# A change to a kernel

A Trainium2 kernel in raw Bass. Each change is traced through the code before it is run; then its result is given, and at the end why.

## The inputs

From the reference program:

~~~python
D_MODEL = 1024
BATCH = 1
SEQ = 256
DEPTH = 2
N_MIXERS = 2
N_POOL_LAYERS = (DEPTH + 1) // 2
N_MOBA_LAYERS = DEPTH // 2
POOL_WINDOWS = (2, 4, 8, 16)
N_POOL_GROUPS = len(POOL_WINDOWS)
POOL_GROUP = D_MODEL // N_POOL_GROUPS
HEAD_DIM = 64
N_HEADS = D_MODEL // HEAD_DIM
MOBA_BLOCK = 256
MOBA_TOPK = 3
Q_CHUNK = 128
NUM_BUCKETS = 32
MAX_DISTANCE = 1024
D_FF = 4 * D_MODEL
EPS = 1e-6
DEPTH_2 = 1
D_CONV = 1024
CONV_K = 31
D_RNN = 1280
LRU_HEADS = 16
LRU_BLOCK = D_RNN // LRU_HEADS
LRU_CONV_K = 4
LRU_C = 8.0
D_FF_2 = ((int(math.ceil(8 * D_MODEL / 3)) + 255) // 256) * 256
IN_SPLITS = (2 * D_CONV, D_RNN, D_RNN, D_MODEL, D_MODEL)
D_IN = sum(IN_SPLITS)
_drawn_inputs = setup_inputs
def setup_inputs(seed=0):
    out = dict(first_inputs(seed))
    for name, value in second_inputs(seed + 1).items():
        if name != "x":
            out[name + "_2"] = value
    return out
def setup_inputs(seed=0):
    import zlib
    import numpy as np
    out = dict(_drawn_inputs(seed))
    spreads = {}
    factors = {'norm_mix': 7.384,
     'norm_mlp': 3.835,
     'pool_scale': 3.608,
     'norm1_g_2': 4.959,
     'b_in_2': 3.388,
     'conv_dw_b_2': 12.495,
     'conv_ln_g_2': 142.965,
     'conv_ln_b_2': 132.477,
     'conv_b_out_2': 92.867,
     'lru_conv_b_2': 12.586,
     'lru_ba_2': 55.546,
     'lru_bx_2': 46.045,
     'norm2_g_2': 17.816,
     'norm_f_g_2': 23.239}
    for name, (base, spread) in spreads.items():
        noise = np.random.default_rng([zlib.crc32(name.encode()), seed]).standard_normal(out[name].shape)
        drawn = base * np.exp(spread * noise) if base else spread * noise
        out[name] = __import__('jax').numpy.asarray(drawn.astype(out[name].dtype))
    for name, factor in factors.items():
        out[name] = (out[name] * factor).astype(out[name].dtype)
    return out
~~~

## The kernel

This version passes the check below. Parts that the changes do not touch are left out, as marked.

~~~python
from contextlib import ExitStack, contextmanager
import math
import numpy as np
import concourse.bass as bass
from concourse import mybir
ALU = mybir.AluOpType
ACT = mybir.ActivationFunctionType
AX = mybir.AxisListType
F32 = mybir.dt.float32
F32R = mybir.dt.float32r
P = 128
SEQ = 256
D = 1024
DC = D // P
FFC = 4 * D // P
RC = 1280 // P
F2C = 2816 // P
HEADS, HD = 16, 64
EPS = 1e-6
WINDOWS = (2, 4, 8, 16)
TAPS, RTAPS = 31, 4
UT = 8
PAIR = 2 * UT * P
RAW = 4
HL = 4
LINE, HALF = 128, 16
ROW = 288
HI_LEAD = 4
LO_LEAD = 3
PHASES = [("pool", 2, 8), ("up0", 32, 32), ("down0", 32, 8), ("qkv", 24, 24), ("o", 8, 8),
# ... lines 31 to 37 stand in the diff
def _phases():
    units = tiles = by_vector = by_scalar = turned = 0
    for name, u, t in PHASES:
        U0[name], B0[name], T0[name], A0[name] = units, tiles + turned, by_vector, by_scalar
        if name == "glu":
            B0[name], turned = tiles + 2, 2
            NATIVE.update(range(units + GLU_SPLIT, units + u))
        if name in WHOLE:
            NATIVE.update(range(units, units + u))
        units, tiles = units + u, tiles + t
        if name in ACT_READS:
            by_scalar += t
        else:
            by_vector += GLU_SPLIT if name == "glu" else t
    return units
N_UNITS = _phases()
N_PAIRS = N_UNITS // 2
def slot_user(u):
    return max(n for n in range(u) if n not in NATIVE and n % HL == u % HL)
def splits(u):
    return u + 1 - sum(n <= u for n in NATIVE)
# ... lines 59 to 71 left out
W2_DONE = {11: (0, 1), 12: (2, 3)}
W2_DONE.update({min(LAST_UNIT[m] + 1, 21): (m,) for m in range(4, 8)})
VEC = {}
def _columns():
    at = 0
    for name, k in (("c", DC), ("b_mod", 96), ("norm_mix", 16), ("norm_mlp", 16), ("pool_scale", 8),
                    ("norm_final", 8), ("norm1", 8), ("norm2", 8), ("norm_f", 8), ("b_in", 52),
                    ("dw_w", TAPS * DC), ("dw_b", DC), ("ln_g", DC), ("ln_b", DC), ("cb", DC),
                    ("rw", RTAPS * RC), ("rb", RC), ("ba", RC), ("bx", RC), ("lam", RC)):
        VEC[name] = at
        at += k
    return at
NVEC = _columns()
def gate_tiles():
    return [sorted({r // P for h in range(m * P // 80, (m * P + P - 1) // 80 + 1)
                    for r in range(80 * h, 80 * h + 80)}) for m in range(RC)]
def gate_stream():
    out = []
    for m, ks in enumerate(gate_tiles()):
        for which in range(2):
            out += [(m, which, k, k == ks[0], k == ks[-1]) for k in ks]
# ... lines 93 to 106 stand in the diff
           for n in range(len(GATES))]
GATE_DONE = [GATE_AT[n][0] for n, g in enumerate(GATES) if g[4]]
ROWS = 4
SLOTS = 5
BATCHES = [((SC1, SH1, G1), g) for g in range(4)] + [((SC2, SH2), g) for g in range(4)]
HEAD = len(BATCHES)
BATCHES += [(48 + 8 * G1, None), (48 + 8 * SC2, None)]
ROW_COUNT = [ROWS if g is None else len(kinds) for kinds, g in BATCHES]
MOD_AT = {("up0", 20): HEAD, ("up0", 28): HEAD + 1}
COLS_AT = {("up0", 22): HEAD, ("up0", 30): HEAD + 1}
def rows_before(b):
    return sum(ROW_COUNT[:b])
def rows_of(b):
    kinds, g = BATCHES[b]
    return [(kinds, p) for p in range(ROWS)] if g is None else [(8 * kind, g) for kind in kinds]
DOTS = [(48 + 8 * SH2, p) for p in range(4)]\
    + [(base, p) for p in range(4) for base in (8 * G2, 48 + 8 * SC1, 48 + 8 * SH1)]\
    + [(48 + 8 * G2, p) for p in range(4)]
DOTS_AT = {("up0", 9 + 3 * d): d for d in range(4)}
DOTS_AT.update({("down0", 8 * p + at): 4 + 3 * p + n for p in range(4) for n, at in enumerate((1, 2, 5))})
# ... lines 127 to 134 left out
def build(nc, weights, w_mod, w_dots, c_row, x_in, vectors, rel_bias, buckets, inv_count, identity, out):
    scratch = nc.dram_tensor("bias_by_distance", [HEADS, 384], F32, kind="Internal").ap()
    with ExitStack() as ctx:
        def sb(name, shape, dt=F32, where=ctx):
            return where.enter_context(nc.sbuf_tensor(name, shape, dt))
        def sem(name):
            return ctx.enter_context(nc.semaphore(name))
# ... lines 142 to 154 left out
        vec = sb("vec", [P, NVEC])
# ... lines 156 to 209 left out
            half_line("o", part)
            o_hi = sb("o_hi", [P, DC, SEQ], F32R, part)
            o_lo = sb("o_lo", [P, DC, SEQ], F32R, part)
        first.close()
        with ExitStack() as part:
            RXW = SEQ + RTAPS - 1
            UW = SEQ + TAPS - 1
            rx = sb("rx", [P, RC, RXW], F32, part)
            with ExitStack() as inner:
                half_line("act", inner)
                act_hi = sb("act_hi", [P, RC, SEQ], F32R, inner)
                act_lo = sb("act_lo", [P, RC, SEQ], F32R, inner)
            a2 = sb("a2", [P, RC, SEQ], F32, part)
            sb("behind_a2", [P, RC * SEQ + 2 * HALF], F32, part)
            u = sb("u", [P, DC, UW], F32, part)
            y = sb("y", [P, DC, SEQ], F32, part)
            grg = sb("grg", [P, RC, SEQ], F32, part)
            rt = sb("rt", [P, RC, SEQ], F32, part)
            ig = sb("ig", [P, RC, SEQ], F32, part)
            av = sb("av", [P, RC, SEQ], F32, part)
            sga = sb("sga", [P, DC, SEQ], F32, part)
            h32 = sga
            sgb = sb("sgb", [P, DC, SEQ], F32, part)
        with ExitStack() as part:
            half_line("f", part)
            f_hi = sb("f_hi", [P, F2C, SEQ], F32R, part)
            f_lo = sb("f_lo", [P, F2C, SEQ], F32R, part)
            yout = sb("yout", [P, DC, SEQ], F32, part)
        four = [ctx.enter_context(nc.psum_tensor(f"bank{b}", [P, 512], F32)) for b in range(4)]
# ... lines 239 to 244 stand in the diff
        lo_done = sem("lo_done")
        pe_units = sem("pe_units")
        tile_read = sem("tile_read")
        mod_in = [sem(f"mod_in{k}") for k in range(SLOTS)]
        mod_rows = sem("mod_rows")
        pick_done = sem("pick_done")
        c_row_in, c_row_act = sem("c_row_in"), sem("c_row_act")
        mod_dots = sem("mod_dots")
        mod_copied = sem("mod_copied")
        mod_cols = sem("mod_cols")
        mod_read = sem("mod_read")
        x_in_s, vec_in, small_in, inv_in = sem("x_in_s"), sem("vec_in"), sem("small_in"), sem("inv_in")
        consts = sem("consts")
        pads = sem("pads")
        c_act = sem("c_act")
        x_sq = sem("x_sq")
        dve = sem("dve_chain")
        stat_in = sem("stat_in")
        stat_mm = sem("stat_mm")
        var_done = sem("var_done")
# ... lines 265 to 283 left out
        qkv_done = sem("qkv_done")
        score_done = sem("score_done")
        logit_done = sem("logit_done")
        max_done = sem("max_done")
        neg_done = sem("neg_done")
        exp_done = sem("exp_done")
        prob_done = sem("prob_done")
        pt_done = sem("pt_done")
        pt_copied = sem("pt_copied")
        vt_done = sem("vt_done")
        vt_copied = sem("vt_copied")
        pv_done = sem("pv_done")
        o_hi_done = sem("o_hi_done")
        o_lo_done = sem("o_lo_done")
        z_done = sem("z_done")
        xb_done = sem("xb_done")
        act_hi_done = sem("act_hi_done")
        act_lo_done = sem("act_lo_done")
        h32_done = sem("h32_done")
        h32_moved = sem("h32_moved")
        rtap_done = sem("rtap_done")
# ... lines 305 to 310 stand in the diff
        mult_done = sem("mult_done")
        hb_done = sem("hb_done")
        ln_sq, ln_silu, ln_hi, ln_lo = sem("ln_sq"), sem("ln_silu"), sem("ln_hi"), sem("ln_lo")
        ln_c, ln_n = sem("ln_c"), sem("ln_n")
        m_done = sem("m_done")
        f_silu, f_prod, f_hi_done, f_lo_done = sem("f_silu"), sem("f_prod"), sem("f_hi_done"), sem("f_lo_done")
        y_scaled, yout_done, stored = sem("y_scaled"), sem("yout_done"), sem("stored")
        def col(name, k, n=1):
            return vec[:, VEC[name] + k:VEC[name] + k + n]
        def loop_units(eng, name, step, end=None):
            n = PHASES[[p[0] for p in PHASES].index(name)][1] if end is None else end
            full = n // 8
            if full > 1:
                with eng.Fori(0, full) as i:
                    for j in range(8):
                        step(i, j)
                tail = range(8 * full, n)
            else:
                tail = range(n)
            for v in tail:
                step(v // 8, v % 8)
        def out_bank(name, v):
            if name in ("down0", "down1"):
                return banks[v % 2]
            if name == "qkv":
                return banks[(v + 2) % 3]
            if name == "w2":
                return banks[(v + 2) % 4 if v < 4 else v]
            if name == "up0" and v in (4, 5, 6):
                return (banks[5], banks[7], banks[4])[v - 4]
            if name == "lru" and 4 <= v < 7:
                return (banks[4], banks[5], banks[7])[v - 4]
            return banks[(B0[name] + v) % 4]
        def freed(name, v):
            v -= 4
            if v < 0:
                at = [p[0] for p in PHASES].index(name) - 1
                name = PHASES[at][0]
                v += PHASES[at][2]
            if name == "glu" and v >= GLU_SPLIT:
                return u_done, v // 2 + 1
            if name in ACT_READS:
                return act_read, A0[name] + v + 1
# ... lines 354 to 359 stand in the diff
            step, count = t.ap[0]
            return bass.AP(t.tensor, t.offset + P - 1, [[step, count], [P, 2], [-1, P]])
        block = ctx.enter_context(nc.Block())
        @block.sync
        def _(sp):
            sp.dma_start(x[:], x_in).then_inc(x_in_s, 16)
            sp.dma_start(vec[:], vectors).then_inc(vec_in, 16)
            def piece(q):
                (kind, n), s = PIECES[q], q % SLOTS
                if q >= SLOTS:
                    before, m = PIECES[q - SLOTS]
                    if before == "rows":
                        sp.wait_ge(mod_rows, m + 1)
                    else:
                        sp.wait_ge(mod_dots, 2 * m + 2)
                src = w_mod if kind == "rows" else w_dots
                sp.dma_start(mod_raw[:, s, :], src[one(n)].rearrange("a p n -> p (a n)")).then_inc(mod_in[s], 16)
            def pair(p, s, base=0):
                if not isinstance(p, int):
                    sp.wait_ge(lo_done, 2 * (p - RAW) + 2 - base)
# ... lines 380 to 393 left out
            pair(0, 0)
            for b in (2, 3, 4):
                pieces(b)
            pair(1, 1)
# ... lines 398 to 400 left out
            pair(2, 2)
            pieces(6)
            pieces(7)
            def pair_and_pieces(p):
                pair(p, p % RAW)
# ... lines 406 to 430 left out
            loops = (U0["glu"] // 2 - p0) // RAW
            with sp.Fori(0, loops) as i:
                for s in range(RAW):
                    pair(4 * i + p0 + s, (p0 + s) % RAW)
            p1 = p0 + RAW * loops
            p0 = N_PAIRS - (N_PAIRS - (max(NATIVE) + 1) // 2 - RAW) // RAW * RAW
            for p in range(p1, p0):
                pair(p, p % RAW)
            with sp.Fori(0, (N_PAIRS - p0) // RAW) as i:
                for s in range(RAW):
                    pair(4 * i + p0 + s, (p0 + s) % RAW, len(NATIVE))
            for n in range(DC // 2):
                sp.wait_ge(yout_done, n + 1)
                sp.dma_start(out[2 * n * P:2 * (n + 1) * P, :].rearrange("(a p) n -> p a n", a=2), yout[:, 2 * n:2 * n + 2, :]).then_inc(stored, 16)
            sp.wait_ge(stored, 16 * (DC // 2))
        @block.gpsimd
        def _(pool):
            nc.gpsimd.memset(cz[:], 0.0).then_inc(consts, 1)
            nc.gpsimd.memset(ones[:], 1.0).then_inc(consts, 1)
            nc.gpsimd.memset(rstd[:, SEQ:SEQ + 2], 1.0).then_inc(consts, 1)
            pool.wait_ge(consts, 3)
            nc.gpsimd.memset(rbx[32:33, :], -1e30).then_inc(consts, 1)
            pool.wait_ge(consts, 4)
            for t in (h_pad, s2, s4, s8):
                nc.gpsimd.memset(t[:, :, 0:16], 0.0).then_inc(consts, 1)
# ... lines 456 to 461 stand in the diff
                by_high(dst, slot, s, r_hi, r_lo, start, w)
                return by_low(dst, slot, s, r_hi, stop, w)
            def by_high(dst, slot, s, r_hi, r_lo, start, w=(w_hi, w_lo)):
                hi = w[0][:, slot, s * P:(s + 1) * P]
                pe.matmul(dst, hi, r_hi, start=start, stop=False, skip_group_check=True)
                pe.matmul(dst, hi, r_lo, start=False, stop=False, skip_group_check=True)
            def by_low(dst, slot, s, r_hi, stop, w=(w_hi, w_lo)):
                lo = w[1][:, slot, s * P:(s + 1) * P]
                return pe.matmul(dst, lo, r_hi, start=False, stop=stop, skip_group_check=True)
            def high_ready(name, i, j):
                pe.wait_ge(hi_done, count_of(name, i, j))
            def low_ready(name, i, j):
                pe.wait_ge(lo_done, count_of(name, i, j))
            def unit_ready(name, i, j):
                high_ready(name, i, j)
                low_ready(name, i, j)
            def row(b, r):
                if r == 0 and b == 1:
                    pe.wait_ge(var_done, 1)
                elif r == 0 and b:
# ... lines 482 to 507 left out
            def stats(ready, src, at=0, dst=stat_bank):
                pe.wait_ge(*ready)
                pe.matmul(dst[:, at:at + SEQ], ones[:], src[:], start=True, stop=True).then_inc(stat_mm, 1)
# ... lines 511 to 541 left out
            pe.matmul(banks[0][0:HEADS, 0:384], rbx[:], bkt[:], start=True, stop=True).then_inc(bias_mm, 1)
# ... lines 543 to 578 left out
            def bank_free(name, i, j):
# ... lines 580 to 583 left out
                elif name in ("rx", "conv", "mix") or name == "glu" and 8 * i + j >= 4:
# ... lines 585 to 587 left out
            def first_two(name, r_hi, r_lo, n, ready, between=None):
                early_chunks = DC - 2
                for part in (range(0, early_chunks), range(early_chunks, DC)):
                    if part[0] and between is not None:
                        between()
                    for j in range(2):
                        dst, slot = out_bank(name, j), (U0[name] + j) % HL
# ... lines 595 to 597 left out
                        for k in part:
                            if j == 0:
                                pe.wait_ge(ready[0], ready[1] + k + 1)
                            by_high(dst[:, 0:n], slot, k, r_hi[:, k, 0:n], r_lo[:, k, 0:n], k == 0)
                        if part[0] == 0:
                            low_ready(name, 0, j)
                        for k in part:
                            mm = by_low(dst[:, 0:n], slot, k, r_hi[:, k, 0:n], k == DC - 1)
                        if part[-1] == DC - 1:
                            mm.then_inc(pe_units, 1)
            def whole(name, i, j, r_hi, r_lo, n):
                high_ready(name, i, j)
                bank_free(name, i, j)
                dst = out_bank(name, 8 * i + j if name in ("up0", "qkv") else j)
                for k in range(DC):
                    by_high(dst[:, 0:n], (U0[name] + j) % HL, k, r_hi[:, k, 0:n], r_lo[:, k, 0:n], k == 0)
                low_ready(name, i, j)
                for k in range(DC):
                    mm = by_low(dst[:, 0:n], (U0[name] + j) % HL, k, r_hi[:, k, 0:n], k == DC - 1)
                mm.then_inc(pe_units, 1)
            def down(name, i, j):
                high_ready(name, i, j)
                base = 0 if name == "down0" else 32
                dst = out_bank(name, j // 4)
                if j % 4 == 0:
                    pe.wait_ge(tile_read, 2 * i + (T0[name] + j // 4 - (1 if not isinstance(i, int) or i or j else 3)))
                for s in range(UT):
# ... lines 625 to 627 left out
                    by_high(dst[:, 0:SEQ], (U0[name] + j) % HL, s, hid_hi[:, k, :], hid_lo[:, k, :], k == 0)
                low_ready(name, i, j)
                for s in range(UT):
                    k = 8 * (j % 4) + s
                    mm = by_low(dst[:, 0:SEQ], (U0[name] + j) % HL, s, hid_hi[:, k, :], k == FFC - 1)
# ... lines 633 to 691 left out
            def weigh(a):
# ... lines 693 to 695 left out
                for e in range(2):
                    dst = o_bank[64 * e:64 * e + 64, :]
                    pe.matmul(dst[:, 0:256], vtok[:, a % 2, 64 * e:64 * e + 64], pT[:, e, 0:256], start=True, stop=False,
                              skip_group_check=True)
                    mm = pe.matmul(dst[:, 128:256], vtok[:, a % 2, 128 + 64 * e:192 + 64 * e], pT[:, e, 256:384],
# ... lines 701 to 743 left out
            def native(name, v, src):
# ... lines 745 to 748 left out
                for k in range(DC):
                    if name == "glu" and v == GLU_SPLIT:
# ... lines 751 to 757 left out
            first_two("glu", xg_hi, xg_lo, SEQ, (xg_lo_done, 24), glu_sums)
            for v in range(2, 16):
                if v < GLU_SPLIT:
                    whole("glu", v // 8, v % 8, xg_hi, xg_lo, SEQ)
                else:
                    native("glu", v, h32)
# ... lines 764 to 781 left out
            for name in ("gb", "ga"):
# ... lines 783 to 834 left out
            for v in range(11, 22):
                high_ready("w2", 0, v)
                for s in range(UT):
                    m, k = LAST_TILES[UT * (v - 11) + s]
                    by_high(banks[m][:, 0:SEQ], (U0["w2"] + v) % HL, s, f_hi[:, k, :], f_lo[:, k, :], k == 0)
                low_ready("w2", 0, v)
                for s in range(UT):
                    m, k = LAST_TILES[UT * (v - 11) + s]
                    mm = by_low(banks[m][:, 0:SEQ], (U0["w2"] + v) % HL, s, f_hi[:, k, :], k == F2C - 1)
                mm.then_inc(pe_units, 1)
            stats((acc_done, 53), acc, dst=banks[0])
        @block.scalar
        def _(act):
# ... lines 848 to 878 left out
            act.activation(cz[:, :, 31:32], vec[:, VEC["c"]:VEC["c"] + DC].rearrange("p (c a) -> p c a", a=1),
                           ACT.Silu).then_inc(c_act, 1)
            act.activation(sp[:, 0, :], col("lam", 0, RC), ACT.Abs).then_inc(c_act, 1)
            act.wait_ge(c_act, 2)
            act.activation(sp[:, 1, :], sp[:, 0, :], ACT.Exp, scale=-1.0).then_inc(c_act, 1)
            root(1)
            def modulated(g, b):
                act.wait_ge(xr_done, g + 1)
                act.wait_ge(gain_done, b + 1)
                for m in (2 * g, 2 * g + 1):
                    act.activation(h_pad[:, m, 16:], h_pad[:, m, 16:], ACT.Identity, bias=modv[:, 8 * SH1 + m:8 * SH1 + m + 1],
                                   scale=gain[:, 0, m:m + 1]).then_inc(h_done, 1)
            def high_square(g, b):
                act.wait_ge(gain_done, b + 1)
                for m in (2 * g, 2 * g + 1):
                    act.wait_ge(tile_read, m + 1)
                    act.activation(xg_hi[:, m, 0:SEQ], x[:, m, :], ACT.Copy, scale=gain[:, 1, m:m + 1]).then_inc(xg_hi_done, 1)
# ... lines 896 to 922 left out
            def res_square(name, n, i, j, gains, m_end=None):
# ... lines 924 to 927 left out
                if gains is not None:
                    act.activation(chunk(xg_hi, m), chunk(x, m), ACT.Copy, scale=gains(m)).then_inc(xg_hi_done, 1)
                if name == "down1":
                    act.activation(sq[:, 0, :], chunk(x, m), ACT.Square)
                    act.activation(sq[:, 1, :], chunk(x, m), ACT.Square, scale=col_at("norm_final", m)).then_inc(sq_done, 1)
                else:
                    act.activation(sq[:, j % 2, :], chunk(x, m), ACT.Square).then_inc(sq_done, 1)
            def col_at(name, m):
                return vec[:, bass.ds(m + VEC[name], 1)] if not isinstance(m, int) else col(name, m)
            def gain_at(n):
                return lambda m: gain[:, n, one(m)]
            def up(name, i, j):
                act.wait_ge(tile_read, 8 * i + (T0[name] + j + 1))
                base = 0 if name == "up0" else 32
                act.activation(ub[:, j % 2, :], ab[:, j % 2, 0:SEQ], ACT.Relu, bias=ab[:, j % 2, SEQ:SEQ + 1]).then_inc(relu_done, 1)
# ... lines 943 to 974 left out
            def exps(a):
                act.wait_ge(neg_done, a + 1)
                for e in range(2):
                    act.activation(prob[:, e, 0:128], logit[:, e, 0:128], ACT.Exp, bias=smx[:, e, 2:3], accum_out=smx[:, e, 4:5])
                    act.activation(prob[:, e, 128:384], logit[:, e, 128:384], ACT.Exp, bias=smx[:, e, 3:4],
# ... lines 980 to 988 left out
            def projected(j, part):
# ... lines 990 to 996 left out
                act.activation(reverse(qT[:, j % 2, :]) if part == 0 else (kT, vT)[part - 1][:, j % 2, :],
                               ab[:, v % 2, 0:SEQ].rearrange("p (b n) -> p b n", b=2) if part == 0 else ab[:, v % 2, 0:SEQ], ACT.Identity,
                               bias=ab[:, v % 2, SEQ:SEQ + 1]).then_inc(qkv_done, 1)
# ... lines 1000 to 1012 left out
                if a >= 1:
                    o_high(a - 1)
                if j < DC:
                    projected(j, 2)
            copy_pt(DC - 1, 0)
            copy_pt(DC - 1, 1)
            o_high(DC - 1)
            act.wait_ge(gain_done, HEAD + 5)
            for j in range(8):
                res_square("o", 2, 0, j, gain_at(3))
                split("o", 0, j)
            up_phase("up1", 4)
            loop_units(act, "down1", lambda i, j: down("down1", i, j, 3, lambda m: gain1[:, one(m)]))
            def activate(name, n, k, dst, func, b):
                act.wait_ge(tile_read, T0[name] + n + 1)
                act.activation(dst, ab[:, n % 2, 0:SEQ], func, bias=col("b_in", b)).then_inc(z_done, 1)
            def activate_psum(name, n, dst, func, b):
                act.wait_ge(pe_units, U0[name] + n + 1)
                act.activation(dst, out_bank(name, n)[:, 0:SEQ], func, bias=col("b_in", b)).then_inc(act_read, 1)
            def xb_high(m):
                act.wait_ge(xb_done, m + 1)
# ... lines 1034 to 1040 stand in the diff
                act.wait_ge(z_done, 8 + m + 1)
                act.activation(newt[:, m % 2, :], rx[:, m, 0:SEQ], ACT.Identity, bias=col("rb", m), scale=col("rw", m)).then_inc(rtap_done, 1)
            for v in range(16):
                m = v // 2
                if v == 0:
                    root(5)
                if v == 8:
                    root(6)
                if v == 1:
                    act.wait_ge(pads, 2)
                if v % 2 == 1:
                    if m >= 2:
                        act.wait_ge(u_done, m - 1)
                    if v < GLU_SPLIT:
                        act.wait_ge(tile_read, T0["glu"] + v + 1)
                        src = ab[:, 1, 0:SEQ]
                    else:
                        act.wait_ge(pe_units, U0["glu"] + v + 1)
                        src = out_bank("glu", v)[:, 0:SEQ]
                    act.activation(sq[:, m % 2, :], src, ACT.Sigmoid, bias=col("b_in", v)).then_inc(z_done, 1)
                elif m >= 1:
                    first_tap(m - 1)
                split("glu", v // 8, v % 8)
            for v in range(10):
                activate("rx", v, v, rx[:, v, RTAPS - 1:], ACT.Identity, 16 + v)
# ... lines 1066 to 1084 left out
            for v in range(GATE_UNITS):
                while g < 20 and GATE_DONE[g] == v:
                    m, which = g // 2, g % 2
                    act.wait_ge(pe_units, U0["gates"] + v + 1)
                    act.activation((rt, ig)[which][:, m, :], out_bank("gates", g)[:, 0:SEQ], ACT.Sigmoid,
                                   bias=col(("ba", "bx")[which], m)).then_inc(act_read, 1)
# ... lines 1091 to 1093 left out
            for m in range(RC):
                act.activation(av[:, m, :], rt[:, m, :], ACT.Exp, scale=sp[:, 6, m:m + 1]).then_inc(decay_done, 1)
            for m in range(RC):
                act.activation(rt[:, m, :], rt[:, m, :], ACT.Tanh, scale=sp[:, 7, m:m + 1]).then_inc(decay_done, 1)
            for v in range(8):
                activate_psum("gb", v, sgb[:, v, :], ACT.Sigmoid, 44 + v)
# ... lines 1100 to 1105 left out
                split("gb", 0, v)
            for v in range(8):
                activate_psum("ga", v, sga[:, v, :], ACT.Sigmoid, 36 + v)
            def ln_activate(m):
                act.activation(y[:, m, :], y[:, m, :], ACT.Silu, bias=col("ln_b", m), scale=col("ln_g", m)).then_inc(ln_silu, 1)
# ... lines 1111 to 1127 left out
            for m in range(8):
                res_square("mix", 4, 0, m, lambda m: col("norm2", m))
# ... lines 1130 to 1145 left out
            for v in range(22):
                for m in W2_DONE.get(v, ()):
                    res_square("w2", 5, 0, m, None)
                    act.activation(yout[:, m, :], x[:, m, :], ACT.Copy, scale=col("norm_f", m)).then_inc(y_scaled, 1)
# ... lines 1150 to 1152 left out
        def _(ve):
# ... lines 1154 to 1166 left out
            def rsqrt(n, dst, first=True):
# ... lines 1168 to 1170 left out
                link(ve.scalar_tensor_tensor(dst, newt[:, 0, :], 1.5, newt[:, 1, :], ALU.add, ALU.mult))
            def variance(n, nv, src):
                ve.wait_ge(stat_mm, n)
                ve.tensor_scalar(var[:], src[:, 0:SEQ], 1.0 / D, EPS, ALU.mult, ALU.add).then_inc(var_done, 1)
            def norm(n, nv, dst, src=stat_bank):
                variance(n, nv, src)
                rsqrt(nv, dst)
            def over_chunks(t):
                return t.rearrange("p c t -> p t c")
            def mod_group(b):
# ... lines 1181 to 1188 left out
                ve.tensor_tensor(of(modv), src, of(vec, VEC["b_mod"]), ALU.add).then_inc(mod_read, 1)
# ... lines 1190 to 1195 left out
            def dots(d):
# ... lines 1197 to 1201 left out
                for half in range(2):
                    w = mod_raw[:, n % SLOTS, half * D:(half + 1) * D]
                    ve.tensor_tensor_reduce(w, w, c_all[:], 1.0, col("b_mod", at + half), ALU.mult, ALU.add,
                                            accum_out=modv[:, at + half:at + half + 1]).then_inc(mod_dots, 1)
                ve.wait_ge(mod_dots, 2 * d + 2)
                if base == 48 + 8 * SC1:
                    ve.scalar_tensor_tensor(gain[:, 2, 2 * p:2 * p + 2], modv[:, at:at + 2], 1.0, col("norm_mix", 8 + 2 * p, 2), ALU.add,
                                            ALU.mult).then_inc(gain_done, 1)
                    ve.wait_ge(gain_done, HEAD + 1 + p)
            def make_gain(n, sc, norm_col):
                ve.scalar_tensor_tensor(gain[:, n, :], modv[:, sc:sc + DC], 1.0, norm_col, ALU.add, ALU.mult).then_inc(gain_done, 1)
            def shift(at, m=0, n=DC):
                src = modv[:, at + m:at + m + n].rearrange("p (c a) -> p c a", a=1).broadcast_to((P, n, 2))
# ... lines 1215 to 1217 left out
            def softplus():
                ve.wait_ge(c_act, 3)
                link(ve.tensor_scalar(sp[:, 2, :], sp[:, 1, :], 2.0, None, ALU.add))
# ... lines 1221 to 1223 left out
                link(ve.tensor_scalar(sp[:, 4, :], sp[:, 3, :], 1.0 / 17, 1.0 / 15, ALU.mult, ALU.add))
                for k in (13, 11, 9, 7, 5, 3, 1):
                    link(ve.tensor_tensor(sp[:, 4, :], sp[:, 4, :], sp[:, 3, :], ALU.mult))
                    link(ve.tensor_scalar(sp[:, 4, :], sp[:, 4, :], 1.0 / k, None, ALU.add))
                link(ve.scalar_tensor_tensor(sp[:, 5, :], sp[:, 4, :], 2.0, sp[:, 2, :], ALU.mult, ALU.mult))
                link(ve.tensor_scalar(sp[:, 4, :], col("lam", 0, RC), -1.0, 0.0, ALU.mult, ALU.max))
                link(ve.tensor_tensor(sp[:, 5, :], sp[:, 5, :], sp[:, 4, :], ALU.add))
# ... lines 1231 to 1233 left out
            ve.tensor_reduce(acc[:], over_chunks(h_pad[:, :, 16:]), AX.X, ALU.add).then_inc(stat_in, 1)
            ve.wait_ge(vec_in, 16)
            link(ve.tensor_tensor(gain1[:], col("norm_final", 0, DC), col("norm1", 0, DC), ALU.mult))
            norm(1, 1, rstd[:, 0:SEQ])
            def normed(g):
                c = slice(2 * g, 2 * g + 2)
                ve.tensor_tensor(h_pad[:, c, 16:], x[:, c, :], rstd[:, 0:SEQ].rearrange("p (a n) -> p a n", a=1).broadcast_to((P, 2, SEQ)),
                                 ALU.mult).then_inc(xr_done, 1)
            def pool_gain(g, b):
                mod_group(b)
                c = slice(2 * g, 2 * g + 2)
                ve.scalar_tensor_tensor(gain[:, 0, c], modv[:, 8 * SC1 + 2 * g:8 * SC1 + 2 * g + 2], 1.0, col("norm_mix", 2 * g, 2), ALU.add,
                                        ALU.mult).then_inc(gain_done, 1)
                link(ve.tensor_tensor(gate0[:, c], modv[:, 8 * G1 + 2 * g:8 * G1 + 2 * g + 2], col("pool_scale", 2 * g, 2), ALU.mult))
            W, EDGE = slice(16, 16 + SEQ), slice(16, 32)
            def pool_means(g):
# ... lines 1250 to 1254 left out
                for n, t in enumerate(sums):
                    step = 1 << n
                    link(ve.tensor_tensor(t[:, :, W], src[:, :, W], src[:, :, 16 - step:16 - step + SEQ], ALU.add))
# ... lines 1258 to 1260 left out
                link(ve.tensor_tensor(src[:, :, EDGE], src[:, :, EDGE], invc[:, g:g + 1, :].broadcast_to((P, 2, 16)), ALU.mult))
# ... lines 1262 to 1264 left out
            def pool_residual(g):
                ve.wait_ge(pool_mm, g + 1)
                for m in (2 * g, 2 * g + 1):
                    ve.scalar_tensor_tensor(x[:, m, :], pool_bank[:, SEQ * (m % 2):SEQ * (m % 2 + 1)], gate0[:, m:m + 1], x[:, m, :],
                                            ALU.mult, ALU.add).then_inc(tile_read, 1)
            def operand(g, b):
                mod_group(b)
                c = slice(2 * g, 2 * g + 2)
                ve.scalar_tensor_tensor(gain[:, 1, c], modv[:, 8 * SC2 + 2 * g:8 * SC2 + 2 * g + 2], 1.0, col("norm_mlp", 2 * g, 2), ALU.add,
# ... lines 1274 to 1280 left out
                for m in (2 * g, 2 * g + 1):
                    ve.wait_ge(sq_done, m + 1)
                    if m:
                        ve.wait_ge(acc_done, m)
                        ve.tensor_tensor(acc[:], acc[:], sq[:, m % 2, :], ALU.add).then_inc(acc_done, 1)
# ... lines 1286 to 1289 left out
            ve.tensor_reduce(pick[:], ident[:].rearrange("p (c r) -> p r c", c=4)[:, 0:ROWS, :], AX.X, ALU.add).then_inc(pick_done, 1)
# ... lines 1291 to 1293 left out
            ve.tensor_copy(bydist[:], banks[0][0:HEADS, 0:384]).then_inc(bias_cp, 1)
# ... lines 1295 to 1373 left out
            def residual(name, i, j, gate):
                m = 2 * i + j
                dst, src = chunk(x, m), out_bank(name, j)[:, 0:SEQ]
                if gate is None:
                    ve.tensor_tensor(dst, src, dst, ALU.add).then_inc(tile_read, 1)
                else:
                    g = modv[:, gate + m:gate + m + 1] if isinstance(m, int) else modv[:, bass.ds(m + gate, 1)]
                    ve.scalar_tensor_tensor(dst, src, g, dst, ALU.mult, ALU.add).then_inc(tile_read, 1)
            def finish(name, n, i, j, gains):
                m = 2 * i + j
                if gains is not None:
                    ve.wait_ge(xg_hi_done, 2 * i + (8 * n + j + 1))
                    src = xg_hi[:, one(m), 0:SEQ].rearrange("p a n -> p (a n)")
                    dst = xg_lo[:, one(m), 0:SEQ].rearrange("p a n -> p (a n)")
                    ve.scalar_tensor_tensor(dst, chunk(x, m), gains(m), src.bitcast(F32), ALU.mult, ALU.subtract)\
# ... lines 1389 to 1391 left out
                if name == "down1":
                    ve.wait_ge(acc2_done, 2 * i + (j + 1))
                    ve.tensor_tensor(acc2[:], acc2[:], sq[:, 1, :], ALU.add).then_inc(acc2_done, 1)
                ve.tensor_tensor(acc[:], acc[:], sq[:, 0 if name == "down1" else j % 2, :], ALU.add).then_inc(acc_done, 1)
# ... lines 1396 to 1412 left out
            def logits(a):
                ve.wait_ge(toep_in[a % 2], 32 * (a // 2 + 1))
                ve.wait_ge(score_done, a + 1)
                ve.scalar_tensor_tensor(logit[:], s_banks[:, :, 0:384], float(HD) ** -0.5, toep[:, a % 2, :, :],
                                        ALU.mult, ALU.add).then_inc(logit_done, 1)
# ... lines 1418 to 1464 left out
            make_gain(3, 48 + 8 * SC2, col("norm_mlp", 8, DC))
# ... lines 1466 to 1477 left out
            for v in range(32):
                down("down1", 3, v // 8, v % 8, 48 + 8 * G2, lambda m: gain1[:, one(m)])
            def scaled(name, v, w=SEQ):
                ve.wait_ge(pe_units, U0[name] + v + 1)
                ve.tensor_tensor(ab[:, v % 2, 0:SEQ], out_bank(name, v)[:, 0:SEQ], rstd[:, 0:SEQ], ALU.mult).then_inc(tile_read, 1)
            def recurrent_conv(m):
                ve.wait_ge(rtap_done, m + 1)
                t = newt[:, m % 2, :]
                for k in (1, 2):
                    link(ve.scalar_tensor_tensor(t, rx[:, m, k:k + SEQ], col("rw", RC * k + m), t, ALU.mult, ALU.add))
                ve.scalar_tensor_tensor(rx[:, m, 3:3 + SEQ], rx[:, m, 3:3 + SEQ], col("rw", RC * 3 + m), t, ALU.mult, ALU.add)\
                    .then_inc(xb_done, 1)
            def low(n, m, src, ready):
                ve.wait_ge(*ready)
                ve.wait_ge(act_hi_done, n + 1)
                ve.tensor_tensor(act_lo[:, m, :], src, act_hi[:, m, :].bitcast(F32), ALU.subtract).then_inc(act_lo_done, 1)
            def xb_low(m):
                low(m, m, rx[:, m, 3:3 + SEQ], (xb_done, m + 1))
            def taps(n0, n1):
                for n in range(n0, min(n1, LAST_TAPS)):
# ... lines 1498 to 1507 stand in the diff
                taps(done[0], done[0] + n)
                done[0] += n
            for v in range(16):
                m = v // 2
                if v == 0:
                    split("glu", 0, 0)
                    ve.wait_ge(stat_mm, 6)
                    link(ve.tensor_scalar(acc2[:], stat_bank[:, 0:SEQ], 1.0 / D, EPS, ALU.mult, ALU.add))
                    link(ve.tensor_scalar(newt[:, 1, :], acc2[:], EPS, None, ALU.mult))
                    ve.scalar_tensor_tensor(var[:], stat_bank[:, SEQ:2 * SEQ], 1.0 / D, newt[:, 1, :], ALU.mult, ALU.add)\
                        .then_inc(var_done, 1)
                    rsqrt(5, rstd[:, 0:SEQ])
                if v == 8:
                    ve.tensor_copy(var[:], acc2[:]).then_inc(var_done, 1)
                if v == 9:
                    rsqrt(6, rstd1[:])
                if v < GLU_SPLIT:
                    if v >= 2 and v % 2 == 0:
                        ve.wait_ge(u_done, m)
                    elif v >= 2:
                        ve.wait_ge(z_done, m)
                    scaled("glu", v)
                if v:
                    split("glu", v // 8, v % 8)
                if v < 8:
                    ve.scalar_tensor_tensor(h32[:, v, :], x[:, v, :], gain1[:, v:v + 1], rstd[:, 0:SEQ], ALU.mult, ALU.mult).then_inc(h32_done, 1)
                if v % 2 == 1:
                    ve.wait_ge(z_done, m + 1)
                    if v == 1:
                        ve.wait_ge(pads, 2)
                    src = ab[:, 0, 0:SEQ] if v < GLU_SPLIT else out_bank("glu", v - 1)[:, 0:SEQ]
                    ve.scalar_tensor_tensor(u[:, m, TAPS - 1:], src, col("b_in", v - 1), sq[:, m % 2, :],
                                            ALU.add, ALU.mult).then_inc(u_done, 1)
                more_taps(TAPS_AT["glu"][v])
            for v in range(20):
                if v < 10:
                    ve.wait_ge(z_done, 8 + max(v - 1, 0))
                    scaled("rx", v)
                    split("rx", v // 8, v % 8)
                else:
                    split("rg", (v - 10) // 8, (v - 10) % 8)
                for m in range(RC):
                    if REC_AT[m] == v - 1:
                        xb_low(m)
                for m in range(RC):
                    if REC_AT[m] == v:
                        recurrent_conv(m)
                more_taps(TAPS_AT["rx"][v])
            for v in range(GATE_UNITS):
                split("gates", 0, v)
                more_taps(TAPS_AT["gates"][v])
            def recurrence(m):
                link(ve.tensor_tensor_scan(rt[:, m, :], av[:, m, :], ig[:, m, :], 0.0, ALU.mult, ALU.add))
                if m % 2 == 1:
                    ve.tensor_tensor(rt[:, m - 1:m + 1, :], rt[:, m - 1:m + 1, :], grg[:, m - 1:m + 1, :], ALU.mult).then_inc(hb_done, 1)
            for v in range(16):
                if v == 0:
                    ve.wait_ge(act_read, A0["gates"] + 20)
                    link(ve.tensor_tensor(ig[:], ig[:], rx[:, :, RTAPS - 1:], ALU.mult))
                if v == MULT_AT:
                    ve.wait_ge(decay_done, 2 * RC + 1)
                    ve.scalar_tensor_tensor(rt[:], a2[:], 1.0, rt[:], ALU.add, ALU.mult).then_inc(mult2_done, 1)
                if v == MULT_AT + 2:
                    ve.wait_ge(mult_done, 1)
                    link(ve.tensor_tensor(ig[:], ig[:], rt[:], ALU.mult))
                more_taps(TAPS_AT["gb"][v])
                for m in range(RC):
                    if HB_AT[m] == v:
                        recurrence(m)
            def final_gain(m0, m1):
                for m in range(m0, m1):
                    ve.scalar_tensor_tensor(x[:, m, :], x[:, m, :], col("norm_final", m), rstd1[:], ALU.mult, ALU.mult)
            def gated(m):
                ve.wait_ge(pe_units, U0["lru"] + (5 if m < 4 else LRU_UNIT[m] + 1))
                if m == 0:
                    ve.wait_ge(act_read, A0["ga"] + 8)
                ve.tensor_tensor(sgb[:, m, :], out_bank("lru", m)[:, 0:SEQ], sgb[:, m, :], ALU.mult).then_inc(tile_read, 1)
            def ln_scale(n):
                c = slice(2 * n, 2 * n + 2)
                ve.tensor_tensor(y[:, c, :], y[:, c, :], sq[:, 0:1, :].broadcast_to((P, 2, SEQ)), ALU.mult).then_inc(ln_n, 1)
            def ln_low(m):
# ... lines 1589 to 1594 stand in the diff
            ve.wait_ge(stat_mm, 7)
            link(ve.tensor_scalar(newt[:, 0, :], stat_bank[:, 0:SEQ], 1.0 / D, None, ALU.mult))
            ve.tensor_tensor(y[:], y[:], newt[:, 0:1, :].broadcast_to((P, DC, SEQ)), ALU.subtract).then_inc(ln_c, 1)
            final_gain(4, 8)
            ve.wait_ge(ln_sq, 1)
            ve.tensor_reduce(acc2[:], over_chunks(u[:, :, 0:SEQ]), AX.X, ALU.add).then_inc(stat_in, 1)
            split("lru", 0, 7)
            norm(8, 7, sq[:, 0, :])
            ln_scale(0)
            for m in range(4):
                gated(m)
            for n in range(1, 4):
                ln_scale(n)
            split("lru", 1, 0)
            for m in range(3):
                ln_low(m)
            gated(4)
            split("lru", 1, 1)
            for m in range(3, 5):
                ln_low(m)
            gated(5)
# ... lines 1616 to 1620 left out
            for m in range(8):
                ve.wait_ge(pe_units, U0["conv"] + m + 1)
                ve.scalar_tensor_tensor(sga[:, m, :], out_bank("conv", m)[:, 0:SEQ], col("cb", m), sga[:, m, :], ALU.add,
# ... lines 1624 to 1629 left out
                ve.tensor_tensor(sga[:, m, :], sga[:, m, :], sgb[:, m, :], ALU.add).then_inc(m_done, 1)
            low(RC + 7, 7, sga[:, 7, :], (m_done, 8))
            clear(4)
            for m in range(8):
# ... lines 1634 to 1636 left out
                if m:
                    finish("mix", 4, 0, m - 1, lambda m: col("norm2", m))
            finish("mix", 4, 0, 7, lambda m: col("norm2", m))
# ... lines 1640 to 1670 left out
            norm(10, 9, rstd[:, 0:SEQ], banks[0])
            ve.wait_ge(y_scaled, DC)
            for c in range(0, DC, 2):
                ve.tensor_tensor(yout[:, c:c + 2, :], yout[:, c:c + 2, :],
                                 rstd[:, 0:SEQ].rearrange("p (a n) -> p a n", a=1).broadcast_to((P, 2, SEQ)), ALU.mult).then_inc(yout_done, 1)
# ... lines 1676 to 1693 left out
def stream(inputs):
# ... lines 1695 to 1722 left out
    order = {"rx": range(16, 26), "glu": [x for m in range(8) for x in (m, 8 + m)], "rg": range(26, 36),
             "gb": range(44, 52), "ga": range(36, 44)}
    for name in ("glu", "rx", "rg"):
# ... lines 1726 to 1734 left out
    for name in ("gb", "ga"):
# ... lines 1736 to 1748 left out
def layouts(inputs):
# ... lines 1750 to 1754 left out
        at = P * (base % 48 + 2 * p)
# ... lines 1756 to 1758 left out
    parts = [("c", inputs["c"]), ("b_mod", b_mod), ("norm_mix", inputs["norm_mix"]), ("norm_mlp", inputs["norm_mlp"]),
             ("pool_scale", inputs["pool_scale"]), ("norm_final", inputs["norm_final"]), ("norm1", inputs["norm1_g_2"]),
             ("norm2", inputs["norm2_g_2"]), ("norm_f", inputs["norm_f_g_2"]), ("b_in", None),
             ("dw_w", inputs["conv_dw_w_2"]), ("dw_b", inputs["conv_dw_b_2"]), ("ln_g", inputs["conv_ln_g_2"]),
# ... lines 1763 to 1765 left out
    assert [p[0] for p in parts] == list(VEC)
# ... lines 1767 to 1792 left out
~~~

## The check

Each version is built for the chip and then run in the instruction-level simulator with its race detector on. The run must end, and the outputs must be finite and agree with the reference within bounds. A version can fail by a data race, a semaphore race, a deadlock, NaN or inf, wrong values, a read of memory that it has not written, or a refusal by the build. The simulator fills memory that was never written with NaN and refuses most reads of bytes that still belong to an earlier tile.

## Change 1, to the kernel above

~~~diff
--- before.py
+++ after.py
@@ -31,7 +31,8 @@
           ("up1", 32, 32), ("down1", 32, 8), ("glu", 16, 16), ("rx", 10, 10), ("rg", 10, 10),
           ("gates", 8, 20), ("gb", 8, 8), ("ga", 8, 8), ("lru", 10, 8), ("conv", 8, 8),
           ("mix", 8, 8), ("ffn", 44, 44), ("w2", 22, 8)]
-GLU_SPLIT = 8
+GLU_SPLIT = 16
+POOL_TAPS = 2
 WHOLE = ("rg", "gb", "ga", "lru")
 ACT_READS = ("rg", "gates", "gb", "ga")
 U0, B0, T0, A0, NATIVE = {}, {}, {}, {}, set()
@@ -93,14 +94,14 @@
     return out
 GATES = gate_stream()
 GATE_UNITS = 8
-LAST_TAPS = (TAPS - 1) * DC
+LAST_TAPS = (TAPS - 1) * (DC - POOL_TAPS)
 REC_AT = (1, 3, 5, 7, 9, 10, 11, 12, 13, 14)
 MULT_AT = 3
 HB_AT = (6, 7, 8, 9, 10, 11, 12, 13, 14, 15)
-TAPS_AT = {"glu": [0, 0, 0, 0, 1, 1, 1, 1] + 5 * [7] + 3 * [4],
+TAPS_AT = {"glu": [0, 0, 0, 0, 0, 1, 1, 1] + 8 * [2],
            "rx": 5 * [3, 0] + 5 * [4] + 2 * [8] + 3 * [5],
            "gates": 5 * [3] + 3 * [5],
-           "gb": [1, 9, 15, 1, 9, 1, 4, 4] + 8 * [6]}
+           "gb": [1, 9, 13, 1, 5, 1, 3, 3] + 8 * [4]}
 TAPS_AT["gb"][-1] = LAST_TAPS
 GATE_AT = [(n * GATE_UNITS // len(GATES),
             n - sum(t * GATE_UNITS // len(GATES) < n * GATE_UNITS // len(GATES) for t in range(len(GATES))))
@@ -239,6 +240,7 @@
         s_banks = ctx.enter_context(nc.psum_tensor("s_banks", [P, 2, 512], F32))
         banks = four + [s_banks[:, e, :] for e in range(2)] + [ctx.enter_context(nc.psum_tensor(f"bank{b}", [P, 512], F32)) for b in (6, 7)]
         row_banks, col_bank, pool_bank, stat_bank = (banks[4], banks[6]), banks[5], banks[7], banks[6]
+        tap_banks = (banks[4], banks[5], banks[7])
         v_bank, t_banks, o_bank = banks[6], (banks[7], banks[6]), banks[3]
         landed = [sem(f"landed{k}") for k in range(RAW)]
         hi_done = sem("hi_done")
@@ -305,6 +307,7 @@
         ytap_done = sem("ytap_done")
         u_done = sem("u_done")
         tap_done = sem("tap_done")
+        pool_tap = sem("pool_tap")
         act_read = sem("act_read")
         decay_done = sem("decay_done")
         mult2_done = sem("mult2_done")
@@ -354,6 +357,10 @@
             return tile_read, T0[name] + v + 1
         def one(i, k=1):
             return bass.ds(i, k) if not isinstance(i, int) else slice(i, i + k)
+        def tap_sum(m):
+            if m >= DC - POOL_TAPS:
+                return y[:, m, :]
+            return tap_banks[m // 2][:, SEQ * (m % 2):SEQ * (m % 2 + 1)]
         def chunk(t, i, w=SEQ):
             return t[:, one(i), 0:w].rearrange("p a n -> p (a n)")
         def reverse(t):
@@ -456,6 +463,15 @@
             pool.wait_ge(pe_units, U0["glu"])
             nc.gpsimd.memset(rx[:, :, 0:RTAPS - 1], 0.0).then_inc(pads, 1)
             nc.gpsimd.memset(u[:, :, 0:TAPS - 1], 0.0).then_inc(pads, 1)
+            pool.wait_ge(pads, 2)
+            for n in range((TAPS - 1) * POOL_TAPS):
+                k, m = n // POOL_TAPS + 1, DC - POOL_TAPS + n % POOL_TAPS
+                if k == 1:
+                    pool.wait_ge(ytap_done, m + 1)
+                else:
+                    pool.wait_ge(pool_tap, n - POOL_TAPS + 1)
+                nc.gpsimd.scalar_tensor_tensor(y[:, m, :], u[:, m, k:k + SEQ], col("dw_w", DC * k + m), y[:, m, :], ALU.mult, ALU.add)\
+                    .then_inc(pool_tap, 1)
         @block.tensor
         def _(pe):
             def product(dst, slot, s, r_hi, r_lo, start, stop, w=(w_hi, w_lo)):
@@ -1034,7 +1050,7 @@
                 act.activation(act_hi[:, m, :], rx[:, m, RTAPS - 1:], ACT.Copy).then_inc(act_hi_done, 1)
             def first_tap(m):
                 act.wait_ge(u_done, m + 1)
-                act.activation(y[:, m, :], u[:, m, 0:SEQ], ACT.Identity, bias=col("dw_b", m), scale=col("dw_w", m)).then_inc(ytap_done, 1)
+                act.activation(tap_sum(m), u[:, m, 0:SEQ], ACT.Identity, bias=col("dw_b", m), scale=col("dw_w", m)).then_inc(ytap_done, 1)
             def recurrent_first(m):
                 if m >= 2:
                     act.wait_ge(xb_done, m - 1)
@@ -1498,10 +1514,11 @@
                     pair, k, m = n // (2 * (TAPS - 1)), n % (2 * (TAPS - 1)) // 2 + 1, n % 2
                     m += 2 * pair
                     if k == 1:
-                        ve.wait_ge(ytap_done, m + 1)
+                        ve.wait_ge(ytap_done, 2 * pair + 2)
                     else:
                         ve.wait_ge(tap_done, n - 1)
-                    ve.scalar_tensor_tensor(y[:, m, :], u[:, m, k:k + SEQ], col("dw_w", DC * k + m), y[:, m, :], ALU.mult, ALU.add)\
+                    dst = y[:, m, :] if k == TAPS - 1 else tap_sum(m)
+                    ve.scalar_tensor_tensor(dst, u[:, m, k:k + SEQ], col("dw_w", DC * k + m), tap_sum(m), ALU.mult, ALU.add)\
                         .then_inc(tap_done, 1)
             done = [0]
             def more_taps(n):
@@ -1589,6 +1606,7 @@
                 ve.wait_ge(ln_hi, m + 1)
                 ve.tensor_tensor(xg_lo[:, m, 0:SEQ], y[:, m, :], xg_hi[:, m, 0:SEQ].bitcast(F32), ALU.subtract).then_inc(ln_lo, 1)
             ve.wait_ge(tap_done, LAST_TAPS)
+            ve.wait_ge(pool_tap, (TAPS - 1) * POOL_TAPS)
             ve.tensor_reduce(acc2[:], over_chunks(y[:]), AX.X, ALU.add).then_inc(stat_in, 1)
             ve.wait_ge(h32_done, DC)
             final_gain(0, 4)
~~~

### Trace

1. Hunks, in order.
 - `GLU_SPLIT` goes from 8 to 16 and `POOL_TAPS = 2` is new. This alters `NATIVE`, `T0` and `freed`.
 - `LAST_TAPS` becomes 30·6 = 180, and the `TAPS_AT` lists change.
 - `tap_banks` is banks 4, 5 and 7. `pool_tap` is a new semaphore, and `tap_sum(m)` selects a PSUM half for m < 6 and `y[:, m]` for 6 and 7.
 - The pool queue gains 60 `scalar_tensor_tensor` taps on `y` chunks 6 and 7.
 - `first_tap` on ScalarE writes `tap_sum(m)`.
 - Vector taps wait `ytap_done >= 2*pair+2`, accumulate in PSUM, and write `y` at k = 30.
 - The layer norm additionally waits `pool_tap >= 60`.

2. Counts. U0: glu 162, rx 178, rg 188, gates 198, gb 206, lru 222. `range(units + 16, units + 16)` is empty, so `NATIVE` holds rg, gb, ga and lru, 36 units. `by_vector` adds 16 for glu, so `T0["rx"] = T0["glu"] + 16`. `splits`, `slot_user` and the `len(NATIVE)` base all derive from `NATIVE`. The counts agree.

3. Can the sixteen glu units deadlock? Vector step v runs `scaled`, needing `pe_units` v+1 and producing `tile_read` v+1. ScalarE step v (odd) waits for that and raises `z_done`. Vector then forms `u`. PE unit v waits in `freed` for `tile_read` T0+v-3, from vector step v-4. With leads of 4 and 3, splits run ahead as they did for v < 8. For `sq`, ScalarE waits `u_done >= m-1`, issued two pairs earlier. No cycle appears in the printed lines; the body of `split` is left out.

4. Banks for glu and rx. `whole` uses j = v%8, and 8 is a multiple of 4, so the bank matches `out_bank("glu", v)`. For rx v = 0, `freed` gives glu 12 and returns `tile_read, T0["glu"]+13`, because 12 < 16. That is the scaled read of the same bank.

5. Removed native glu. `native` has a special case `if name == "glu" and v == GLU_SPLIT`, never reached now. It plausibly waited for `h32`; its body is left out. Does rg then read `h32` unordered? `h32` is written at vector steps 0 to 7. PE passes rx 0 only after `tile_read` T0+13, raised by a later vector instruction. The Trainium skill states VectorE's queue is strict FIFO, and the passing code already relies on a later increment covering an earlier ScalarE write: `sq[:, 0, :]` in `down1` carries no increment. The order still exists.

6. `ab[:, 0]` across glu to rx. At v = 15 the vector engine reads `ab[:, 0]` for `u[:, 7]`. Then come taps 17 and 18 (cumulative count 3 after v = 7, two per step after that), and then `scaled("rx", 0)` overwrites `ab[:, 0]`. Inside glu the even steps wait `u_done, m`; rx v = 0 waits only `z_done 8`, raised before that `u`. Tap 18 waits `tap_done >= 17`, which covers only taps up to 16, issued before `u`. So no semaphore orders this write after the read. Both are on VectorE: the later write is issued behind the read, with two taps and a `pe_units` wait between. The skill's measured hazard is read-after-write, not an overwrite of an already consumed input. This remains a residual risk, dependent on how strictly the detector treats one engine's write after its own read.

7. ScalarE against VectorE in a tap bank. m = 0 and 1 share bank 4. Could ScalarE write half 1 while VectorE adds into half 0? Vector taps at n = 0 and 1 wait `ytap_done >= 2`, so both first taps are done. At n = 60 the wait is 4 (bank 5), at n = 120 it is 6 (bank 7). Meanwhile ScalarE writes only later banks, or `y` for 6 and 7. The changed wait closes it.

8. Progress of those waits. The first vector tap is at glu step 5. `first_tap(1)` runs at ScalarE step 4, after `u_done >= 2` from vector step 3, and before that step's split. It cannot block. Cumulative taps: 19 after glu, 85 after rx, 115 after gates. Pair 1 needs `first_tap(3)` at ScalarE step 8, pair 2 needs `first_tap(5)` at step 12. At gb's last step `LAST_TAPS` flushes the rest to 180.

9. Tap chain. For k > 1, n waits `tap_done >= n-1`, so tap n-2, the same chunk's predecessor, has finished. At k = 30, `dst` is `y[:, m, :]` and the running sum is read from PSUM; each chunk m < 6 gets `y` exactly there. Operands: `u` in SBUF, one fp32 PSUM tensor, an SBUF pointer scalar. The PSUM page's limit of one PSUM tensor input for VectorE and 4-byte writes are both met. ScalarE fills each 256-column half first.

10. Other users of banks 4, 5, 7. Score, transpose, row and pool uses precede glu; `glu_sums` feeds `stat_bank`, bank 6. gates, gb and ga use banks 0 to 3. lru v = 4, 5, 6 use 4, 5, 7: can PE start them before the last taps? `gated` waits for five units for the first four tiles: 5·8 = 40 weight tiles = 4 tiles × 10 k. Those need every hidden chunk, hence `hb_done` 5. In gb step 15, `more_taps` is issued before `recurrence(9)`, which links its scan and then increments `hb_done`. The taps precede it in the queue. The PE lru loop itself is left out, but tiles 4 onward follow the first four.

11. GpSimd taps. For k = 1 the wait is `ytap_done` 7 or 8; n > 1 waits `pool_tap >= n-1`, the same chunk's previous tap, so the Q7 overlap hazard is covered too. `u[:, m]` is complete since `first_tap` waited `u_done`; the pads are the pool's own, behind `pads >= 2`. All operands are SBUF, so the ban on PSUM for GpSimd is respected. The slice ends at 30+256 = 286 = UW. No printed line shows this opcode on GpSimd, nor one forbidding it; the Trainium skill does not say, beyond giving elementwise work as possible there.

12. Consumers. Reduction of `y` follows `tap_done >= 180` and `pool_tap >= 60`; each count is raised by one engine. Later writes of `u` follow that reduction. Tap order per chunk is unchanged, so the sums match. No buffers grow and one semaphore is added.

13. Weighing. The riskiest new accesses are the PSUM sums, closed by `ve.wait_ge(ytap_done, 2 * pair + 2)` and by the taps preceding the last `hb_done`. The remaining doubt is the `ab[:, 0]` overwrite at rx 0, whose order is only the vector queue's own; a race report there would be the first fault. The forecast is a pass.

Verdict before the run: it passes the check (chance of passing: 66 in 100).

### Result

The version was refused by the build.

~~~text
ValueError: I-514: Engine Pool is invalid for TensorScalarPtr instruction. Must be DVE. A scalar_tensor_tensor runs only on the Vector engine (DVE), and the compiler refuses the program. Use nc.vector.scalar_tensor_tensor
  line 1808, in kernel: build(nc, *args, out)
  line 453, in build: @block.gpsimd
  line 473, in _: nc.gpsimd.scalar_tensor_tensor(y[:, m, :], u[:, m, k:k + SEQ], col("dw_w", DC * k + m), y[:, m, :], ALU.mult, ALU.add)\
~~~

## Trying a fix

Step 11 left this opcode's place on GpSimd open, and the build answers: I-514, a TensorScalarPtr on Pool, is refused at line 473, the `nc.gpsimd.scalar_tensor_tensor` over `y[:, m, :]`. The repair here keeps Pool's taps, using only `tensor_tensor`. Step 6's unguarded `ab[:, 0]` overwrite gains its missing `u_done` wait.

~~~diff
--- before.py
+++ after.py
@@ -465,12 +465,14 @@
             nc.gpsimd.memset(u[:, :, 0:TAPS - 1], 0.0).then_inc(pads, 1)
             pool.wait_ge(pads, 2)
-            for n in range((TAPS - 1) * POOL_TAPS):
-                k, m = n // POOL_TAPS + 1, DC - POOL_TAPS + n % POOL_TAPS
+            c, prod = slice(DC - POOL_TAPS, DC), slice(DC - 2 * POOL_TAPS, DC - POOL_TAPS)
+            for k in range(1, TAPS):
                 if k == 1:
-                    pool.wait_ge(ytap_done, m + 1)
+                    pool.wait_ge(ytap_done, DC)
                 else:
-                    pool.wait_ge(pool_tap, n - POOL_TAPS + 1)
-                nc.gpsimd.scalar_tensor_tensor(y[:, m, :], u[:, m, k:k + SEQ], col("dw_w", DC * k + m), y[:, m, :], ALU.mult, ALU.add)\
-                    .then_inc(pool_tap, 1)
+                    pool.wait_ge(pool_tap, 2 * k - 2)
+                w = col("dw_w", DC * k + DC - POOL_TAPS, POOL_TAPS).rearrange("p (c a) -> p c a", a=1).broadcast_to((P, POOL_TAPS, SEQ))
+                nc.gpsimd.tensor_tensor(y[:, prod, :], u[:, c, k:k + SEQ], w, ALU.mult).then_inc(pool_tap, 1)
+                pool.wait_ge(pool_tap, 2 * k - 1)
+                nc.gpsimd.tensor_tensor(y[:, c, :], y[:, c, :], y[:, prod, :], ALU.add).then_inc(pool_tap, 1)
         @block.tensor
         def _(pe):
@@ -1518,4 +1520,6 @@
                     else:
                         ve.wait_ge(tap_done, n - 1)
+                    if k == TAPS - 1 and m >= DC - 2 * POOL_TAPS:
+                        ve.wait_ge(pool_tap, (TAPS - 1) * POOL_TAPS)
                     dst = y[:, m, :] if k == TAPS - 1 else tap_sum(m)
                     ve.scalar_tensor_tensor(dst, u[:, m, k:k + SEQ], col("dw_w", DC * k + m), tap_sum(m), ALU.mult, ALU.add)\
@@ -1559,4 +1563,6 @@
             for v in range(20):
                 if v < 10:
+                    if v == 0:
+                        ve.wait_ge(u_done, DC)
                     ve.wait_ge(z_done, 8 + max(v - 1, 0))
                     scaled("rx", v)
~~~

Each tap becomes a multiply and an add over chunks 6 and 7 together, 60 increments in all, so the layer norm's count holds. The product sits in `y` chunks 4 and 5, which Vector writes only at n = 178 and 179, now behind `pool_tap` 60; Pool waits on nothing Vector does later, so no cycle arises. The separate rounding is small. The refusal came before the later blocks were built, so a hidden fault in the PSUM sums is the main risk. Chance of passing: 66 in 100.

The patched version passed the check.

The run confirms that the build accepts `tensor_tensor` on Pool and that the check passes; the patched version was not run on a chip. The patch cures the fault. The message did not require the taps to stay on Pool: it names `nc.vector.scalar_tensor_tensor`, and two `tensor_tensor` instructions per tap are the choice that keeps them there. The `u_done` wait has no part in curing the refusal and was never tested alone, so the forecast's "missing" is not shown. The call of `first_tap(7)`, which the wait for `ytap_done` 8 needs, is in left-out lines, so the printed lines alone do not prove that no cycle arises; the passing run shows that the program ends. The forecast's "which Vector writes only at n = 178 and 179" holds for the taps only: `ve.tensor_tensor(y[:], y[:]` writes those chunks later, behind `pool_tap`. The last two Vector taps give up overlap with Pool.

## Why change 1 failed

The deciding rule is the build's own: an instruction form is legal only on the engines that accept it, and this fused form belongs to VectorE, whatever the waits, banks or values around it. Before the change these lines were protected because every convolution tap on `y` after the first was issued through `ve`, and the printed Pool compute was `memset` alone.

On a chip. The build refuses this version, so no program exists and nothing reaches a chip.

The trace in hindsight. Step 11 went wrong. It checked waits, slice ends and memories of the Pool taps, then closed with "No printed line shows this opcode on GpSimd, nor one forbidding it" and treated an absent rule as permission. The printed code offered a warning: every other printed `scalar_tensor_tensor` is issued through `ve`, while printed GpSimd compute is only `memset`. That made refusal the first risk.

Step 13 then ranked the `ab[:, 0]` overwrite of step 6 as the main doubt and left the opcode out. The patched version adds `ve.wait_ge(u_done, DC)` exactly there. Whether its absence would have been reported is not known: the build stopped the first run, and no run left that wait out.

The count of 60 increments that the layer norm waits for in step 12 holds, and the patched version still ends at it. The PSUM sums of steps 7 to 10 are kept in it, with one added wait before each of the last two taps, and passed the check.

To carry over. When a change moves an instruction to another engine, check that the engine accepts that very instruction form, pointer scalar included, before tracing its waits. A fused `scalar_tensor_tensor` belongs to VectorE; on GpSimd the patched version uses two `tensor_tensor` instructions.
